# A change to a kernel

A Trainium2 kernel in raw Bass. Each change is traced through the code before it is run; then its result is given, and at the end why.

## The inputs

From the reference program:

~~~python
D_MODEL = 1024
BATCH = 1
SEQ = 256
DEPTH = 2
F32 = jnp.float32
RMS_EPS = 1e-6
NEG = -1e30
N_ATTN_HEADS = 8
ATTN_HEAD_DIM = 64
ATTN_WIDTH = N_ATTN_HEADS * ATTN_HEAD_DIM
REL_BUCKETS = 32
REL_MAX_DIST = 1024
SSD_HEADS = 24
SSD_HEAD_DIM = 64
SSD_INNER = SSD_HEADS * SSD_HEAD_DIM
SSD_GROUPS = 4
SSD_STATE = 128
SSD_CONV = 4
SSD_CHUNK = 128
SSD_XBC = SSD_INNER + 2 * SSD_GROUPS * SSD_STATE
SWA_KV_HEADS = 2
SWA_WINDOW = 128
SWA_BLOCK = 128
GDN_HEADS = 12
GDN_HEAD_DIM = 128
GDN_INNER = GDN_HEADS * GDN_HEAD_DIM
GDN_CONV = 4
GDN_CHUNK = 64
MOBA_BLOCK = 256
MOBA_TOPK = 3
MOBA_QBLOCK = 128
FFN_DIM = 2816
FFN_CONV = 3
MIX_WIDTH = SSD_INNER + ATTN_WIDTH
AB_SIZES = (SSD_INNER, SSD_XBC, SSD_HEADS, ATTN_WIDTH, SWA_KV_HEADS * ATTN_HEAD_DIM, SWA_KV_HEADS * ATTN_HEAD_DIM)
AB_COLS = sum(AB_SIZES)
AB_SPLITS = tuple(int(v) for v in np.cumsum(AB_SIZES)[:-1])
CD_COLS = sum(CD_SIZES)
CD_SPLITS = tuple(int(v) for v in np.cumsum(CD_SIZES)[:-1])
~~~

The reference program's inputs, by name, type and shape:

~~~text
x: float32 [1, 256, 1024]
c: float32 [1, 1024]
rel_bias: float32 [32, 8]
norm_w: float32 [2, 4, 1024]
ada_w: float32 [2, 1024, 6144]
ada_b: float32 [2, 6144]
ab_w_in: float32 [1, 1024, 4888]
ab_w_out: float32 [1, 2048, 1024]
ssd_conv_w: float32 [1, 4, 2560]
ssd_conv_b: float32 [1, 2560]
ssd_dt_bias: float32 [1, 24]
ssd_a_log: float32 [1, 24]
ssd_d: float32 [1, 24]
ssd_norm_w: float32 [1, 1536]
swa_sinks: float32 [1, 8]
cd_w_in: float32 [1, 1024, 7704]
cd_w_out: float32 [1, 2048, 1024]
gdn_conv_w: float32 [1, 4, 4608]
gdn_dt_bias: float32 [1, 12]
gdn_a_log: float32 [1, 12]
gdn_norm_w: float32 [1, 128]
ffn_w_up: float32 [2, 1024, 5632]
ffn_conv_w: float32 [2, 3, 5632]
ffn_conv_b: float32 [2, 5632]
ffn_w_down: float32 [2, 2816, 1024]
~~~

## The kernel

This version passes the check below. Parts that the changes do not touch are left out, as marked.

~~~python
from contextlib import ExitStack
import numpy as np
import concourse.bass as bass
from concourse import mybir
F32 = mybir.dt.float32
F32R = mybir.dt.float32r
ACT = mybir.ActivationFunctionType
ALU = mybir.AluOpType
AX = mybir.AxisListType
ds = bass.ds
P = 128
D_MODEL, SEQ = 1024, 256
DT = D_MODEL // P
# ... lines 14 to 21 left out
XBC_T, ZT, GQ_T, MIX_T = 20, 12, 36, 16
def layout():
    parts, n = {}, 0
    for name, count in (("dt0", 1), ("conv0", XBC_T), ("q0", 4), ("k0", 1), ("v0", 1), ("z0", ZT), ("out0", MIX_T),
                        ("up0", 2 * FT), ("down0", FT), ("dt1", 1), ("conv1", GQ_T), ("q1", 4), ("k1", 4), ("v1", 4),
                        ("z1", ZT), ("out1", MIX_T), ("up1", 2 * FT), ("down1", FT)):
        parts[name] = (n, count)
        n += count
    return parts, n
PARTS, UNITS = layout()
# ... lines 32 to 42 stand in the diff
    PRM[_name] = PRM_COLS
    PRM_COLS += _rows
PRM_G = -(-PRM_COLS // P)
ROW = {"dt_bias0": 0, "a_log0": 24, "d": 48, "sinks": 72, "dt_bias1": 80, "a_log1": 92}
ROW_COLS = 104
BASE = 16
LEVELS = 2
CST, CST_COLS = {}, 0
for _name, _n in (("ident", 128), ("ident_wrap", 64), ("eps", 2), ("ones", 128), ("triu", 128), ("triu_chunk", 128), ("same_chunk", 128),
                  ("keep", 128), ("keep_chunk", 64), ("level", LEVELS * 64),
                  ("ident_chunk", 64), ("pick", 255), ("four", 8), ("mod_four", 4)):
    CST[_name] = CST_COLS
    CST_COLS += _n
CST_FIRST = CST["ones"]
def constants():
    c = np.zeros((P, CST_COLS), np.float32)
    p, f = np.arange(P)[:, None], np.arange(P)[None, :]
    put = lambda name, v: c.__setitem__((slice(None), slice(CST[name], CST[name] + v.shape[1])), v)
    put("ident", np.eye(P))
# ... lines 62 to 69 left out
    for lv in range(LEVELS):
        b = BASE << lv
        m = (s // (2 * b) == t // (2 * b)) & (s // b % 2 == 0) & (t // b % 2 == 1)
        c[:, CST["level"] + lv * GC:CST["level"] + (lv + 1) * GC] = m
# ... lines 74 to 90 left out
def build(nc, w_dram, ada_dram, x_dram, prm_dram, row_dram, cst_dram, bucket_dram, rel_dram, scratch, out_dram):
    with ExitStack() as ctx:
        sem = lambda name: ctx.enter_context(nc.semaphore(name))
# ... lines 94 to 105 left out
        KB = 1024
# ... lines 107 to 112 left out
        cst = sb("cst", [P, CST_COLS])
# ... lines 114 to 117 left out
        c_cols = sb("c_cols", [P, DT])
# ... lines 119 to 124 left out
        ada_rows = sb("ada_rows", [P, 2, P], at=extra)
# ... lines 126 to 130 left out
        ada_pairs = sb("ada_pairs", [P, 2, 2, P], at=arena + 60 * KB)
        ada_sum = sb("ada_sum", [P, 2, 4, P], at=extra + 8 * KB)
        assert cursor[0] <= nc.sbuf_usable_end, (cursor[0], nc.sbuf_usable_end)
        conv0 = sb("conv0", [P, XBC_T, SEQ], at=arena)
        conv1 = sb("conv1", [P, GQ_T, SEQ], at=arena)
        convs = (conv0, conv1)
# ... lines 137 to 200 left out
        PB = [ctx.enter_context(nc.psum_tensor(f"proj{i}", [P, 512], F32)) for i in range(4)]
        AB = [ctx.enter_context(nc.psum_tensor(f"acc{i}", [P, 512], F32)) for i in range(4)]
        BANKS = PB + AB
        ada_ps = AB[3]
        def C(name, a=0, n=None, p0=0, p1=P):
            n = n or 128
            return cst[p0:p1, CST[name] + a:CST[name] + a + n]
        EPS = cst[:, CST["eps"]:CST["eps"] + 1]
        acc = lambda k: AB[k // 2][:, (k % 2) * SEQ:(k % 2 + 1) * SEQ]
        y_bank = lambda a, b: AB[2 * b + a]
# ... lines 211 to 218 left out
        ada_rows_mm, ada_copied = sem("ada_rows_mm"), sem("ada_copied")
        ada_terms, ada_added, mods_read = sem("ada_terms"), sem("ada_added"), sem("mods_read")
# ... lines 221 to 223 left out
        gain_made, g_spread, g_copied = (sem(n) for n in ("gain_made", "g_spread", "g_copied"))
# ... lines 225 to 277 left out
        before = {n: max((m for m in freed if m < n and bank_id(m) == bank_id(n)), default=None) for n in freed}
# ... lines 279 to 291 left out
        def w_half(n, a):
            if n in FIRST:
                return first_hi[:, a], first_lo[:, a], raw[:, n % 4, 4 * a:4 * a + 4]
            s = (2 * n + a) % 4
            return w_hi[:, s], w_lo[:, s], raw[:, n % 4, 4 * a:4 * a + 4]
        def ada_slots(m, count=1):
            if 8 <= m < 16:
                return (ada_first if m < 12 else ada_ssd)[:, m % 4:m % 4 + count], 16
            units_ = next(q for q in ADA_RINGS if m in q)
# ... lines 301 to 309 stand in the diff
            names.setdefault(name, len(names))
            assert len(names) <= 34
            return small[p0:p1, names[name], a:a + n]
        NORM_AT = {"y_ms": 0, "y_part": 4, "y_rms": 6, "y_inv": 8, "x_ms": 10, "x_rms": 12, "x_inv": 14, "root_table": 16, "x_part": 17}
        M = lambda name, a, n: S("norm", NORM_AT[name] + a, n)
        def bc(ap, *shape):
            return ap.broadcast_to(list(shape))
        def backwards(ap):
            return ap[:, ::-1]
        def one(ap):
            return ap.rearrange("p (a t) -> p a t", a=1)
        last_copy = {q: freed[PARTS[q][0] + PARTS[q][1] - 1][1] for q in ("k0", "v0", "z0", "k1", "v1", "z1")}
        O_BANK = (AB[3], PB[2])
        Y_BANK = (AB[2], AB[3], PB[2])
# ... lines 324 to 333 stand in the diff
        for k in range(5, 20, 4):
            ADA_AFTER["down0", k] = 52 + k - 5
        def k_tail(name, k):
            if name == "out1":
                return not 2 <= k < 14
            count = {"down0": 20}.get(name, 4)
            return k >= count if isinstance(k, int) else count <= 4
        V_BANK = (PB[0], PB[1])
        OUT_STEPS = [(g, b) for b in range(NB) for g in range(GH // 4)]
        GRAM_BANK = (PB[2], AB[3], PB[3], PB[0], PB[3], PB[0])
        SCAN_O = (PB[1], PB[2], PB[3])
        solved_bank = lambda n: PB[0] if n == 11 else AB[n % 2]
# ... lines 346 to 357 left out
        def _(sp):
            def load_w(n, i=0):
                if n >= 4:
                    sp.wait_ge(w_split, 8 * i + 2 * n - 6)
                sp.dma_start(raw[:, n % 4].rearrange("p (o a) b -> p o (a b)", o=1),
                             w_dram[:, ds(4 * i + n, 1), :]).then_inc(w_landed[n % 4], 16)
            def load_ada(m):
                slot, size = ada_slots(m)
                if 24 <= m < 36:
                    sp.wait_ge(ada_rows_mm, m // 4 - 1)
                elif 8 <= m < 16:
                    pass
                elif any(m in q and m - size in q for q in ADA_RINGS) and not 16 <= m < 24:
                    if m - size in ADA_SUMMED:
                        sp.wait_ge(ada_terms, 8 * ada_group(m - size) + 8)
                    else:
                        sp.wait_ge(ada_rows_mm, (m - size) // 4 + 1)
                sp.dma_start(slot.rearrange("p o a b -> p o (a b)"), ada_dram[:, m:m + 1, :]).then_inc(ada_mids if 8 <= m < 12 else ada_landed[m % 8], 16)
            def stream(n0, end):
                if end - n0 >= 4:
                    with sp.Fori(0, (end - n0) // 4) as i:
                        for j in range(4):
                            load_w(n0 + j, i)
                for n in range(n0 + (end - n0) // 4 * 4, end):
                    load_w(n)
# ... lines 383 to 386 left out
            sp.dma_start(cst[:, 0:CST_FIRST], cst_dram[:, 0:CST_FIRST]).then_inc(in_landed[1], 16)
            for m in range(4):
                load_ada(m)
# ... lines 390 to 392 left out
            for m in range(4, 12):
                load_ada(m)
            for half in range(2):
                for m in range(12, 16):
                    sp.dma_start(ada_slots(m)[0][:, :, 4 * half:4 * half + 4].rearrange("p o a b -> p o (a b)"),
                                 ada_dram[:, m:m + 1, 4 * half * P:4 * half * P + 4 * P]).then_inc(ada_late if half else ada_early, 16)
            for n in range(4):
                load_w(n)
# ... lines 401 to 403 left out
            sp.dma_start(cst[:, CST_FIRST:CST_COLS], cst_dram[:, CST_FIRST:CST_COLS]).then_inc(in_landed[5], 16)
# ... lines 405 to 407 left out
            n_q0, n_z0, n_out0, n_up0, n_down0, n_q1, n_out1, n_up1 = (
                PARTS[q][0] for q in ("q0", "z0", "out0", "up0", "down0", "q1", "out1", "up1"))
            stream(4, n_q0 + 2)
            for k in range(4):
                load_w(n_q0 + 2 + k)
                load_ada(16 + k)
            load_w(n_z0)
            load_w(n_z0 + 1)
            for k in range(4):
                for m in range(20 + 4 * k, 24 + 4 * k):
                    load_ada(m)
                load_w(n_z0 + 2 + k)
            stream(n_z0 + 6, n_z0 + 8)
            sp.wait_ge(s_ready, 4)
            for m in range(36, 40):
                load_ada(m)
            stream(n_z0 + 8, n_z0 + 10)
            for m in range(40, 44):
                load_ada(m)
            stream(n_z0 + 10, n_out0 + 7)
            sp.wait_ge(d_gated, 4)
            for m in range(44, 52):
                load_ada(m)
            stream(n_out0 + 7, n_up0 + 4)
            for m in range(52, 60):
                load_ada(m)
            stream(n_up0 + 4, n_down0 + 4)
            for k in range(12):
                load_w(n_down0 + 4 + k)
                if k >= 4:
                    load_ada(56 + k)
# ... lines 439 to 458 stand in the diff
            stream(n_out1 + 6, n_out1 + 9)
            for k in (0, 2, 4):
                load_ada(86 + k)
                load_ada(87 + k)
                load_w(n_out1 + 9 + k)
                load_w(n_out1 + 10 + k)
            stream(n_out1 + 15, n_up1 + 4)
            sp.wait_ge(ada_added, 92)
            for m in range(92, 96):
                load_ada(m)
# ... lines 469 to 471 left out
                sp.dma_start(out_dram[:, b, c], x[:, b, c]).then_inc(out_stored, 16)
            sp.wait_ge(out_stored, 48)
        @block.tensor
        def _(pe):
            def mm(out, a, b, start=True, stop=True):
                return pe.matmul(out, a, b, start=start, stop=stop, skip_group_check=True)
            def ada_quad(i):
                def landed():
# ... lines 480 to 486 stand in the diff
                else:
                    landed()
                if i >= 2:
                    pe.wait_ge(ada_copied, i - 1)
                for k in range(8):
# ... lines 492 to 503 stand in the diff
                for q in range(len(ADA_GROUPS[p])):
                    last = mm(bank[:, m + q:m + q + 1], ada_buffer(p)[:, q], C("ones", 0, 1))
                last.then_inc(ada_added, len(ADA_GROUPS[p]))
            def ada_with(name, k):
                if isinstance(k, int) and (name, k) in ADA_AFTER:
                    m = ADA_AFTER[name, k]
                    ada_sums(m, ADA_BANK[name])
            def project_first(n, norm):
# ... lines 512 to 534 left out
            def turn_dt(layer):
                bank = banks[PARTS[f"dt{layer}"][0]]
                pe.wait_ge(dt_copied, layer + 1)
                for b in range(NB):
                    last = mm(bank[:, SEQ + 24 * b:SEQ + 24 * b + 24], dt_rows[:, b * P:b * P + P], C("ident", 0, 24))
                last.then_inc(dt_turned, 1)
            def project(name, some=None, done=0):
                n0 = PARTS[name][0]
                def step(k, i, j):
                    if isinstance(k, int) and k < done:
                        return
                    n = n0 + j
                    if name == "up0" and isinstance(k, int) and k == 3:
                        pe.wait_ge(mods_read, 4)
                    if before[n] is not None:
                        s, at, per = freed[before[n]]
                        pe.wait_ge(s, 4 * per * i + at)
                    for a in range(2):
                        pe.wait_ge(w_split, 8 * i + 2 * n + a + 1)
                        hi, lo, _ = w_half(n, a)
                        for q in range(4):
                            t = 4 * a + q
                            for p_, (u, v) in enumerate(((hi, h_hi), (hi, h_lo), (lo, h_hi))):
                                last = mm(banks[n][:, 0:SEQ], u[:, q], v[:, t], t == 0 and p_ == 0, t == 7 and p_ == 2)
                        last.then_inc(w_used, 1)
                    if name[:-1] == "conv" and isinstance(k, int) and k == 1:
                        turn_dt(int(name[-1]))
                    ada_with(name, k)
                if some is None:
                    units(pe, name, step)
                else:
                    for k in some:
                        step(k, 0, k)
            def project_values(some):
# ... lines 569 to 574 stand in the diff
                    for a in range(2):
                        pe.wait_ge(w_split, 2 * (n0 + k) + a + 1)
                        hi, lo, _ = w_half(n0 + k, a)
                        t = 2 * k + a
                        for p_, (u, v) in enumerate(((hi, h_hi), (hi, h_lo), (lo, h_hi))):
                            for b in range(NB):
# ... lines 581 to 587 stand in the diff
                def products(k, a, b):
                    s, t = tile_at(k) if cnt == MIX_T else k, slice(b * P, b * P + P)
                    hi, lo = (w.rearrange("p a b -> p (a b)") for w in w_half(n0 + k, a)[:2])
                    mm(y_bank(a, b)[:, :], a_hi[:, s, t], hi, k == 0, False)
                    mm(y_bank(a, b)[:, :], a_lo[:, s, t], hi, False, False)
                    return mm(y_bank(a, b)[:, :], a_hi[:, s, t], lo, False, k == cnt - 1)
                def operand(k):
                    if cnt != MIX_T:
                        pe.wait_ge(g_ready, FT * (post // 2) + k + 1)
                    elif k >= 4:
                        pe.wait_ge(mix_ready, 12 * (post // 2) + k - 3)
                for k in some:
                    if k == cnt - 2:
                        for b in range(NB):
# ... lines 602 to 612 left out
                            if b == 0:
                                ada_with(name, k)
# ... lines 615 to 621 left out
                    ada_with(name, k)
                    if k == (10 if cnt == MIX_T else 16):
                        spread_gain(post)
            def spread_gain(post):
                layer, which = post // 2, 2 * (post % 2) + 1
                pe.wait_ge(gain_made, 4 * layer + which + 2)
                for k in range(DT):
                    last = mm(G_BANKS[post][k // 4][:, (k % 4) * P:(k % 4) * P + P], bc(gain[:, layer, which, k:k + 1], P, P), C("ident"))
# ... lines 630 to 641 left out
            def spread_rows(out, cols):
                for b in range(NB):
                    last = mm(out[:, b * P:b * P + P], bc(cols[:, b:b + 1], P, P), C("ident"))
                return last
            def keep_busy(post, name, count):
                n = PARTS[name][0]
                pe.wait_ge(g_copied, 2 * post + 2)
                s, at, _ = freed[before[n]]
                pe.wait_ge(s, at)
                for _ in range(count):
                    mm(banks[n][:, :], C("ident"), cst[:, 0:512])
            def attention(layer):
# ... lines 654 to 658 left out
                for h in range(AH):
# ... lines 660 to 663 left out
                    mm(AB[h % 3][:, 0:SEQ], q_[:, 0:P], k_[:, 0:SEQ])
                    mm(AB[h % 3][:, SEQ:SEQ + P], q_[:, P:2 * P], k_[:, 0:P]).then_inc(s_scored, 1)
                    if layer and h == 2:
                        gram(0, KEYS)
                    if layer == 0 and h == 2:
                        pe.wait_ge(v0_copied, 1)
                        for b in range(NB):
                            last = pe.transpose(banks[PARTS["v0"][0]][:, SEQ + b * P:SEQ + b * P + P], v_rows[:, b * P:b * P + P], C("ident"))
                        last.then_inc(v0_turned, 1)
                if layer == 0:
                    for i in range(3):
                        ada_quad(4 + i)
                        if i:
                            ada_turn(3 + i)
                        project("z0", some=(i,))
                    ada_turn(6)
                else:
# ... lines 681 to 683 left out
                    pe.wait_ge(copied, last_copy["v1"])
# ... lines 685 to 700 left out
                for h in range(AH):
# ... lines 702 to 704 left out
                    for b in range(3):
                        last = pe.transpose(AB[h % 3][:, b * P:b * P + P], scores[:, h, b * P:b * P + P], C("ident"))
# ... lines 707 to 715 left out
                    if layer == 0 and h == 3:
                        ada_quad(7)
                    if layer == 0 and h == 5:
                        project("z0", some=(3,))
                        ada_turn(7)
# ... lines 721 to 741 left out
            def ssd():
                pe.wait_ge(conv_done, XBC_T)
                def item(m):
                    if m >= 4:
                        pe.wait_ge(d_item, m - 3)
                    return AB[m % 4]
                for m in range(7):
                    bank = item(m)
                    for q in range(4):
                        t, b = 4 * (m % 3) + q, m // 3
                        src = conv0[:, t, b * P:b * P + P] if m < 6 else conv0[:, 12 + q, 0:P]
                        last = pe.transpose(bank[:, q * P:q * P + P], src, C("ident"))
                    last.then_inc(d_item_mm, 1)
                ada_quad(8)
# ... lines 756 to 770 left out
                ada_turn(8)
# ... lines 772 to 776 left out
                def decay_rows(n):
# ... lines 778 to 782 left out
                    pick = bc(four[0:64, h0 // 4 + 2 * b:h0 // 4 + 2 * b + 1], 64, P)
                    mm(AB[n % 2][:, :], pick, cum_rows[0:64, b].rearrange("p a b -> p (a b)")).then_inc(d_decay_mm, 1)
                decay_rows(0)
                for n in range(12):
# ... lines 787 to 790 left out
                    if n in (1, 3):
                        ada_quad(9 + n // 2)
                    elif n in (2, 4):
                        ada_turn(8 + n // 2)
# ... lines 795 to 812 left out
                for half in range(2):
                    for q in range(4):
                        out = PB[half][:, :].rearrange("p (g t) -> p g t", g=2)[:, :, 64 * q:64 * q + 64]
                        last = mm(out, bc(C("ident", 32 * q, 1), P, P), group_inv[:, P * half:P * half + P].rearrange("p (g t) -> p g t", g=2))
# ... lines 817 to 833 left out
            def turn_keys(n):
# ... lines 835 to 838 left out
                for q in range(4):
                    b, h = (4 * n + q) // GH, (4 * n + q) % GH
                    last = pe.transpose(AB[n % 4][:, q * P:q * P + P], conv1[:, 12 + h, b * P:b * P + P], C("ident"))
                last.then_inc(k_turned, 1)
            def turn_values(n):
# ... lines 844 to 848 left out
                for q in range(4):
                    b, h = (4 * n + q) // GH, (4 * n + q) % GH
                    last = pe.transpose(AB[(n + 2) % 4][:, q * P:q * P + P], conv1[:, 24 + h, b * P:b * P + P], C("ident"))
                last.then_inc(v_turned, 1)
            def decay_sums():
                pe.wait_ge(gate_ready, 2)
                either = [bc(C("same_chunk", j * GC, 1), P, P) for j in range(2)]
# ... lines 856 to 858 left out
            def decays(n):
# ... lines 860 to 863 left out
                for q in range(4):
                    last = mm(AB[n % 4][:, q * P:q * P + P], bc(S("da", 4 * n + q, 1), P, P), C("triu_chunk"))
                last.then_inc(g_decay_mm, 1)
            def gram(m, which):
                for w, rhs in which:
                    for q in range(8):
                        b, h = (8 * m + q) // GH, (8 * m + q) % GH
                        for j in range(2):
                            t = slice(b * P + j * GC, b * P + j * GC + GC)
                            last = mm(GRAM_BANK[2 * m + w][j * GC:j * GC + GC, q * GC:q * GC + GC], conv1[:, 12 + h, t],
                                      conv1[:, rhs + h, t])
                    last.then_inc(g_gram_mm, 1)
            def take_blocks():
                for q in range(4):
                    mm(BANKS[0][32 * q:32 * q + 32, :], C("pick", 0, 32), cst[:, 0:512])
                for c in range(BASE):
                    for q in range(4):
                        eye = C("ident").rearrange("p (j r) -> p j r", j=2)[:, :, BASE * q:BASE * q + BASE]
                        last = mm(BANKS[0][32 * q:32 * q + NS, 32 * c:32 * c + 32], sys_t[:, :, BASE * q + c], eye)
                last.then_inc(b_mm, 1)
            def return_blocks():
# ... lines 885 to 888 left out
                for u, bank in enumerate(BLOCK_BANKS):
# ... lines 890 to 894 left out
                    for i in range(4):
                        k = 4 * (u % 4) + i
                        src = (rows_ if u < 4 else cols_)[:, :, k]
                        last = pe.transpose(bank[:, i * P:i * P + P], src, C("ident"))
                    last.then_inc(b_mm, 1)
            def gdn():
# ... lines 901 to 926 left out
                def states(n):
# ... lines 928 to 934 left out
                    for q in range(4):
                        h = 4 * g + q
                        pe.wait_ge(c_state, 4 * (3 * (c - 1) + g) + (q + 1 if c > 1 else 4))
                        last = mm(BANKS[0][row_half(c), q * GD:q * GD + GD], conv1[:, 12 + h, c * GC:c * GC + GC], state[:, h])
                        mm(SCAN_O[n % 3][row_half(c + 1), q * GD:q * GD + GD], conv1[:, h, c * GC:c * GC + GC], state[:, h], q == 0, False)
# ... lines 940 to 986 left out
                for n, (g, b) in enumerate(OUT_STEPS):
                    pe.wait_ge(o_scaled, n + 1)
                    pe.wait_ge(*((o_mixed, n - 2) if n >= 3 else (c_o, 10 + n)))
                    for q in range(4):
                        last = mm(PB[1 + n % 3][:, q * P:q * P + P], o_tok[:, b, 4 * g + q], C("ident", GC, P))
# ... lines 992 to 996 left out
            for g in range(PRM_G):
                last = pe.transpose(PB[g // 4][:, (g % 4) * P:(g % 4 + 1) * P], prm_rows[:, g, :], C("ident"))
            last.then_inc(prm_turned, 1)
            pe.wait_ge(c_ready, 1)
            for i in range(4):
                ada_quad(i)
                if i in (1, 3):
                    ada_turn(i - 1)
                if i == 3:
                    continue
                if i == 0:
                    pe.wait_ge(in_landed[4], 32)
                    for v in range(2):
                        last = mm((PB[0], AB[0])[v][0:AH, 0:384], rel[0:33, :], bucket[0:33, v, :])
                    last.then_inc(vec_mm, 1)
                if i == 1:
                    pe.wait_ge(vec_copied, 1)
                    turn_x(0, 0, range(4))
                    ada_turn(1)
                    turn_x(0, 1, range(4))
                if i == 2:
                    pe.wait_ge(mods_read, 1)
            ada_turn(3)
# ... lines 1020 to 1026 left out
            ssd()
            accumulate(0, range(4, MIX_T))
            pe.wait_ge(g_copied, 2)
            for i in (11, 12):
                ada_quad(i)
            turn_x(1, 0, range(4))
            turn_x(1, 1, (0, 1))
            project_first(PARTS["up0"][0], 1)
            for i in (11, 12):
# ... lines 1036 to 1045 stand in the diff
                if k == 0:
                    pe.wait_ge(conv_taps, 3 * (XBC_T + GQ_T))
                if k < 2:
                    turn_keys(2 * k)
                    turn_keys(2 * k + 1)
                if k == 1:
                    decay_sums()
            for k in range(4):
                project("k1", some=(k,))
# ... lines 1055 to 1074 left out
            keep_busy(2, "up1", 4)
# ... lines 1076 to 1081 left out
        def _(act):
# ... lines 1083 to 1087 left out
            def ada_copy(i):
                act.wait_ge(ada_rows_mm, i + 1)
                if i >= 2:
                    act.wait_ge(ada_added, 4 * i - 4)
                act.activation(ada_rows[:, i % 2], quad_rows(i), ACT.Copy).then_inc(ada_copied, 1)
# ... lines 1093 to 1103 left out
            def stream(name, before=None, after=None, some=None):
                n0, cnt = PARTS[name]
                def step(k, i, j):
                    n = n0 + j
                    if name in POSTS:
                        if isinstance(k, int) and k >= cnt - 2:
                            return
                        round_half(n + 2, 0, i)
                        round_half(n + 2, 1, i)
                        if isinstance(k, int) and k == cnt - 3:
                            round_half(n + 3, 0)
                            round_half(n + 3, 1)
                        if isinstance(k, int) and k == (11 if cnt == MIX_T else 17):
                            gain_rows(POSTS.index(name))
                        return
                    round_half(n + 2, 0, i)
                    if n in FIRST:
                        round_half(n + 2, 1)
                    if before is not None:
                        act.wait_ge(w_used, 8 * i + 2 * n + 2)
                        act.nop(nofuse=True)
                        before(k, i, j, banks[n][:, 0:SEQ])
                    if n not in FIRST:
                        round_half(n + 2, 1, i)
                    if after is not None and j:
                        after(k - 1, i, j - 1)
                if some is None:
                    units(act, name, step)
                else:
                    for k in some:
                        step(k, 0, k)
                if after is not None:
                    after(cnt - 1, 0, cnt - 1)
# ... lines 1137 to 1169 left out
            def gain_rows(post):
                act.wait_ge(g_spread, post + 1)
                for a in range(2):
                    act.activation(G_ROWS[post][:, a], G_BANKS[post][a][:, :], ACT.Copy).then_inc(g_copied, 1)
# ... lines 1174 to 1205 left out
            def pre_norm(norm, first_unit):
# ... lines 1207 to 1214 left out
                for k in range(DT):
                    m = k // 2
                    if norm == 0 and k == 4:
                        ada_copy(2)
                        ada_copy(3)
# ... lines 1220 to 1233 left out
            def attention(layer):
                n8 = AH * layer
                if layer:
                    stream("v1", some=(3,))
                    act.wait_ge(w_used, 2 * (PARTS["v1"][0] + 4))
# ... lines 1239 to 1241 left out
                for h in range(AH):
# ... lines 1243 to 1248 left out
                    if layer == 0 and h == 2:
                        ada_copy(4)
# ... lines 1251 to 1254 left out
                if layer == 0:
                    ada_copy(5)
                    stream("z0", copy_z, some=(1,))
                    ada_copy(6)
                else:
                    stream("z1", z_to_silu, some=(0,))
                for h in range(AH):
# ... lines 1262 to 1264 left out
                    act.activation(probs_t[:, h % 4], AB[h % 3][:, 0:384], ACT.Copy).then_inc(s_copied, 1)
# ... lines 1266 to 1269 left out
                    if layer == 0 and h == 4:
                        ada_copy(7)
# ... lines 1272 to 1296 left out
            def ssd():
                flat = lambda ap: ap.rearrange("p a b -> p (a b)")
                def item(m, dst, width=512):
                    act.wait_ge(d_item_mm, m + 1)
                    act.activation(dst, AB[m % 4][:, 0:width], ACT.Copy).then_inc(d_item, 1)
# ... lines 1302 to 1305 left out
                ada_copy(8)
# ... lines 1307 to 1315 left out
                for n in range(12):
# ... lines 1317 to 1319 left out
                    else:
                        if n >= 2:
                            act.wait_ge(d_mmat, n - 1)
                        for q in range(4):
                            last = act.activation(lmat[:, n % 2, q], AB[n % 2][:, q * P:q * P + P], ACT.Relu, scale=-1.0,
# ... lines 1325 to 1327 left out
                    if n >= 6:
                        act.wait_ge(d_y_mm, n - 1)
                        act.activation(flat(cexp[:, n % 2]), AB[n % 2][:, :], ACT.Exp)
# ... lines 1331 to 1335 left out
                    if n in (1, 3):
                        ada_copy(9 + n // 2)
# ... lines 1338 to 1350 left out
            def square(n):
                if n >= 3:
                    act.wait_ge(q_summed, n - 2)
                act.activation(q_sq[:, n % 3], conv1[:, 2 * n:2 * n + 2], ACT.Square).then_inc(q_sqd, 1)
            def key_squares(n):
# ... lines 1356 to 1358 left out
                for q in range(4):
                    act.activation(k_junk[:, q], AB[n % 4][:, q * P:q * P + P], ACT.Square,
# ... lines 1361 to 1369 left out
            def decays(n):
                flat = lambda ap: ap.rearrange("p a b -> p (a b)")
                act.wait_ge(g_diff, n + 1)
                act.activation(flat(egc[:, 4 * n:4 * n + 4]), AB[n % 4][:, :], ACT.Exp)
                d_ = flat(dec[:, 4 * n:4 * n + 4])
                act.activation(d_, d_, ACT.Exp).then_inc(g_decay, 1)
            def gdn():
# ... lines 1377 to 1417 left out
                for n, (g, b) in enumerate(OUT_STEPS):
                    if n in (2, 3):
                        stream("out1", some=(n - 2,))
# ... lines 1421 to 1433 left out
            def mixer(layer):
# ... lines 1435 to 1440 left out
                else:
                    act.wait_ge(conv_done, XBC_T + GQ_T)
                    keys = copy_unit(ACT.Copy, lambda k: att_k[:, k])
                    for k in range(4):
                        stream("q1", query, some=(k,))
# ... lines 1446 to 1452 left out
                    for k in range(4):
                        stream("k1", keys, some=(k,))
# ... lines 1455 to 1466 left out
                    for k in range(3):
                        decays(2 * k)
                        decays(2 * k + 1)
                        stream("v1", some=(k,))
# ... lines 1471 to 1477 left out
            act.activation(c_cols[:, :], prm[:, PRM["c"]:PRM["c"] + 8], ACT.Silu).then_inc(c_ready, 1)
            ada_copy(0)
            mean_squares(0)
            ada_copy(1)
            pre_norm(0, PARTS["dt0"][0])
            mixer(0)
            post_norm(0)
            pre_norm(1, PARTS["up0"][0])
            ada_copy(11)
            ada_copy(12)
            up(0)
# ... lines 1489 to 1494 stand in the diff
            up(1)
            stream("down1")
            post_norm(3)
        @block.vector
        def _(dve):
            chain = [0]
            def link(ins):
                chain[0] += 1
# ... lines 1503 to 1512 left out
            def ada_term(m, k, i=0):
                p = ada_group(m)
                count = len(ADA_GROUPS[p])
                dst, w, c_ = ada_buffer(p)[:, 0:count], ada_slots(m, count)[0][:, :, k], c_cols[:, k:k + 1]
                if k == 0:
                    for q in range(count):
                        dve.wait_ge(ada_landed[(m + q) % 8], 16 * (m // 8) + 8 * i)
                    if p >= 2:
                        dve.wait_ge(ada_added, ADA_GROUPS[p - 2][-1] + 1 + 4 * i)
# ... lines 1522 to 1525 left out
            def stream(name, work=None, after=None, some=None):
                n0, cnt = PARTS[name]
                def step(k, i, j):
                    n = n0 + j
                    halves = [lambda a=a: split_half(n + 2, a, i) for a in range(2)]
                    if name in POSTS and isinstance(k, int) and k >= cnt - 2:
                        return
                    if name in POSTS and isinstance(k, int) and k == cnt - 3:
                        halves += [lambda a=a: split_half(n + 3, a) for a in range(2)]
                    if name in ADA_WITH and not k_tail(name, k):
                        if name == "down0":
                            m, t = ADA_WITH[name] + j // 4 * 4, 2 * (j % 4)
# ... lines 1538 to 1543 left out
                        m, t = ADA_WITH[name] + j // 2 * 2 - 2 * (name[:-1] == "out"), 4 * (j % 2)
# ... lines 1545 to 1558 left out
                    if name == "up0" and isinstance(k, int) and k == 1:
                        read_mods(44, 52, PB[2])
                        make_gain(0, 3, 4)
                    if name == "down1" and isinstance(k, int) and k == 3:
                        read_mods(92, 96, PB[2])
# ... lines 1564 to 1581 left out
            def read_dt(layer):
# ... lines 1583 to 1587 left out
                r0 = ROW[f"dt_bias{layer}"]
                b_ = bc(rows[:, r0:r0 + heads].rearrange("p (a b) -> p a b", a=1), P, 2, heads)
                if layer:
                    link(dve.tensor_copy(two("bx"), v[:, :, 0:heads]))
                dve.tensor_tensor(two("dtx"), v[:, :, layer * heads:(layer + 1) * heads], b_, ALU.add).then_inc(dt_read, 1)
            def conv(layer):
                dst, base, cnt = convs[layer], layer * XBC_T, (XBC_T, GQ_T)[layer]
                def work(k, i, j, ps, halves):
                    dve.wait_ge(conv_first, base + k + 1)
                    taps(lambda t: dst[:, ds(k, 1), t], lambda tap: prm[:, ds(PRM[f"conv{layer}_w"] + tap * cnt + k, 1)],
                         lambda t: one(ps[:, t]), 4, conv_taps, 3 * (base + k), halves)
                    if isinstance(k, int) and k == 1:
                        read_dt(layer)
                stream(f"conv{layer}", work)
            def up(layer):
                base = 2 * FT * layer
                def work(k, i, j, ps, halves):
                    half, s = j % 2, j // 2 % 2
                    y = (yv if half else yg)[:, s]
                    col = half * FT + 2 * i + j // 2
                    dve.wait_ge(up_first, base + k + 1)
                    taps(lambda t: y[:, t], lambda tap: prm[:, ds(PRM["up_w"] + (3 * layer + tap) * 2 * FT + col, 1)],
                         lambda t: ps[:, t], 3, up_taps, 2 * (base + k), halves)
                    if half:
# ... lines 1612 to 1622 left out
            def read_mods(a, b, bank):
                dve.wait_ge(ada_added, b)
                m = mods[:, :, :, :].rearrange("p l s k -> p (l s k)")
                dve.tensor_tensor(m[:, a:b], bank[:, a:b], prm[:, PRM["ada_b"] + a:PRM["ada_b"] + b], ALU.add).then_inc(mods_read, 1)
            def first_mods(half):
                k = slice(4 * half, 4 * half + 4)
                two = lambda ap: ap.rearrange("p (s k) -> p s k", s=2)[:, :, k]
                dve.wait_ge(ada_added, 8 * half + 8)
                dve.tensor_tensor(mods[:, 0, 0:2, k], two(PB[3][:, 0:16]), two(prm[:, PRM["ada_b"]:PRM["ada_b"] + 16]), ALU.add).then_inc(mods_read, 1)
                dve.wait_ge(mods_read, half + 1)
                dve.scalar_tensor_tensor(gain[:, 0, 0, k], mods[:, 0, 1, k], 1.0, prm[:, PRM["norm"] + 4 * half:PRM["norm"] + 4 * half + 4],
                                         ALU.add, ALU.mult).then_inc(gain_made, 1)
            def make_gain(layer, which, mods_at):
                dve.wait_ge(mods_read, mods_at)
# ... lines 1637 to 1645 left out
            def late_gains(name):
                if name == "down0":
                    read_mods(52, 72, PB[0])
                    make_gain(1, 0, 5)
                    make_gain(1, 1, 5)
                elif name == "out1":
                    read_mods(80, 92, PB[1])
                    make_gain(1, 2, 7)
            def post_norm(post):
# ... lines 1655 to 1663 left out
                dve.wait_ge(g_copied, 2 * post + 2)
# ... lines 1665 to 1678 left out
            def unit_x(norm, b):
                dve.wait_ge(x_root, 2 * norm + b + 1)
                link(dve.reciprocal(M("x_inv", b, 1), M("x_rms", b, 1)))
                dve.tensor_scalar(diag[:, b], C("ident"), M("x_inv", b, 1), None, ALU.mult).then_inc(x_diag, 1)
# ... lines 1683 to 1711 left out
            def attention(layer):
# ... lines 1713 to 1715 left out
                for h in range(AH):
                    dve.wait_ge(s_scored, n8 + h + 1)
                    dve.tensor_tensor_reduce(scores[:, h, 0:SEQ], AB[h % 3][:, 0:SEQ], biases[layer][:, h], 1.0, -3e38, ALU.add, ALU.max,
                                             S("max", h, 1)).then_inc(s_biased, 1)
                    dve.tensor_tensor_reduce(scores[:, h, SEQ:384], AB[h % 3][:, SEQ:384], biases[layer][:, h, P:SEQ], 1.0, -3e38, ALU.add, ALU.max,
# ... lines 1721 to 1725 left out
                sink = bc(rows[:, ROW["sinks"]:ROW["sinks"] + 8].rearrange("p (a b) -> p a b", a=1), P, 2, 8)
# ... lines 1727 to 1733 left out
                else:
                    systems(0)
                    stream("v1", some=(3,))
# ... lines 1737 to 1762 left out
            def gates(layer):
# ... lines 1764 to 1781 left out
                a_ = bc(S("a", 0, heads).rearrange("p (a b) -> p a b", a=1), P, 2, heads)
                dve.scalar_tensor_tensor(two("da"), two("dt"), -1.0, a_, ALU.mult, ALU.mult).then_inc(gate_ready, 1)
            def ssd():
# ... lines 1785 to 1790 left out
                for b in range(NB):
                    heads = xs_tok[:, b].rearrange("p (h d) -> p h d", h=24)
                    dve.wait_ge(d_item, 3 * b + 3)
                    link(dve.tensor_tensor(heads, heads, bc(S("dt", 24 * b, 24).rearrange("p (h d) -> p h d", d=1), P, 24, 64),
# ... lines 1795 to 1799 left out
                dve.tensor_tensor(xd[:, :].rearrange("p (h d) -> p h d", h=24), xs_tok[:, 0].rearrange("p (h d) -> p h d", h=24),
                                  bc(S("tail", 0, 24).rearrange("p (h d) -> p h d", d=1), P, 24, 64), ALU.mult).then_inc(d_xd, 1)
# ... lines 1802 to 1805 left out
                for b in range(NB):
                    dve.tensor_tensor(cum_rows[0:64, b], bc(cum_t[0:64, b:b + 1].bitcast(F32), 64, 4, P),
                                      bc(C("mod_four", 0, 4, 0, 64).rearrange("p (a t) -> p a t", t=1), 64, 4, P), ALU.mult).then_inc(d_rows, 1)
                dve.wait_ge(d_item, 9)
                stream("z0", some=(4,))
                def diff(n):
# ... lines 1812 to 1815 left out
                    for q in range(4):
                        last = dve.tensor_scalar(lmat[:, n % 2, q], AB[n % 2][:, q * P:q * P + P], S("cum", 24 * b + h0 + q, 1), 0.0,
                                                 ALU.subtract, ALU.min)
                    last.then_inc(d_diff, 1)
                def weights(n):
# ... lines 1821 to 1824 left out
                    for g in range(h0 // HPG, (h0 + 3) // HPG + 1):
                        q = slice(max(HPG * g - h0, 0), min(HPG * g + HPG - h0, 4))
                        one = (P, q.stop - q.start, P)
                        if b:
                            dve.tensor_tensor(cexp[:, n % 2, q], cexp[:, n % 2, q], bc(conv0[:, 16 + g:17 + g, P:2 * P], *one), ALU.mult)
                        last = dve.tensor_tensor(mmat[:, n % 2, q], lmat[:, n % 2, q], bc(cb[:, b, g:g + 1], *one), ALU.mult)
# ... lines 1831 to 1844 left out
                for b in range(NB):
                    link(dve.tensor_tensor(cb[:, b], cb[:, b], bc(one(C("triu")), P, SSD_G, P), ALU.mult))
# ... lines 1847 to 1875 left out
            stack = lambda ap, n: bc(ap.rearrange("p (s d) -> p s d", d=1), ap.shape[0], ap.shape[1], n)
# ... lines 1877 to 1883 left out
            def keys(n):
# ... lines 1885 to 1887 left out
                dve.tensor_tensor(k_tok[:, b, h:h + 4], AB[n % 4][:, :].rearrange("p (a d) -> p a d", a=4),
# ... lines 1889 to 1894 left out
            def value_tiles(n):
# ... lines 1896 to 1898 left out
                dve.tensor_tensor(v_tok[:, b, h:h + 4], AB[(n + 2) % 4][:, :].rearrange("p (a d) -> p a d", a=4),
                                  stack(S("k_len", 4 * n, 4), GD), ALU.mult).then_inc(v_copied, 1)
            def decays(n):
                keep = bc(C("keep_chunk", 0, GC).rearrange("p (a d) -> p a d", a=1), P, 4, GC)
                dve.wait_ge(g_decay_mm, n + 1)
                ps = AB[n % 4][:, :].rearrange("p (a d) -> p a d", a=4)
# ... lines 1905 to 1912 left out
            def invert_blocks(first, end):
# ... lines 1914 to 1916 left out
                for k in range(first, end):
# ... lines 1918 to 1920 left out
                    link(dve.tensor_tensor(tmp, bc(m_[:, :, below, k:k + 1], *shape), bc(block_inv[:, :, k:k + 1, cols], *shape), ALU.mult))
# ... lines 1922 to 1944 left out
            def gdn():
                def scale_chunks(first, b):
                    t = conv1[:, first:first + GH, b * P:b * P + P]
# ... lines 1948 to 2058 left out
                stream("out1", some=(0,))
# ... lines 2060 to 2065 left out
                stream("out1", some=(1,))
# ... lines 2067 to 2069 left out
                o_rest(5)
            def mixer(layer):
                stream(f"dt{layer}")
                conv(layer)
                dve.wait_ge(dt_read, layer + 1)
                if layer == 0:
                    stream("q0")
                if layer:
                    for k in range(4):
# ... lines 2079 to 2084 stand in the diff
                            for n in range(4):
                                keys(n)
                    for k in range(4):
                        stream("k1", some=(k,))
                        if k == 0:
                            keys(4)
                            keys(5)
                        else:
                            if k == 1:
                                scaled_beta()
                            value_tiles(2 * k - 2)
                            value_tiles(2 * k - 1)
                    for k in range(3):
# ... lines 2098 to 2104 stand in the diff
                if layer == 0:
                    stream("v0")
                    attention(0)
                    ssd()
                    read_mods(16, 44, PB[3])
                    for which_ in range(1, 3):
                        make_gain(0, which_, 3)
                else:
                    attention(1)
# ... lines 2114 to 2121 left out
            for v in range(2):
                last = dve.tensor_copy(bias_vec[0:AH, v], (PB[0], AB[0])[v][0:AH, 0:384])
# ... lines 2124 to 2134 left out
            stream("down0")
            post_norm(1)
            pre_norm(2, PARTS["dt1"][0])
# ... lines 2138 to 2141 left out
            stream("down1")
# ... lines 2143 to 2191 left out
        both = np.stack([unit_columns(w, 0, FT), unit_columns(w, FT * P, FT)], axis=2)
# ... lines 2193 to 2219 left out
~~~

## The check

Each version is built for the chip and then run in the instruction-level simulator with its race detector on. The run must end, and the outputs must be finite and agree with the reference within bounds. A version can fail by a data race, a semaphore race, a deadlock, NaN or inf, wrong values, a read of memory that it has not written, or a refusal by the build. The simulator fills memory that was never written with NaN and refuses most reads of bytes that still belong to an earlier tile.

## Change 1, to the kernel above

~~~diff
--- before.py
+++ after.py
@@ -32,11 +32,12 @@
 ADA_UNITS = 2 * 6 * DT
 FIRST = tuple(PARTS[q][0] for q in ("up0", "dt1", "up1"))
 ADA_QUADS = 13
-ADA_WITH = {"down0": 52, "q1": 72, "k1": 76, "out1": 80, "down1": 92}
-ADA_GROUPS = [range(m, m + 4) for m in range(52, 72, 4)] + [range(m, m + 2) for m in range(72, ADA_UNITS, 2)]
+QUAD_AT = [4 * _i for _i in range(ADA_QUADS)] + [72, 76]
+ADA_WITH = {"down0": 52, "out1": 80, "down1": 92}
+ADA_GROUPS = [range(m, m + 4) for m in range(52, 72, 4)] + [range(m, m + 2) for m in range(80, ADA_UNITS, 2)]
 ADA_SUMMED = range(4 * ADA_QUADS, ADA_UNITS)
 ADA_MID = (*range(20, 24), *range(28, 32))
-ADA_RINGS = {range(0, 16): 8, range(16, 36): 4, range(36, 44): 4, range(44, 72): 8, range(72, 80): 4, range(80, 92): 6, range(92, 96): 8}
+ADA_RINGS = {range(0, 16): 8, range(16, 36): 4, range(36, 44): 4, range(44, 80): 8, range(80, 92): 6, range(92, 96): 8}
 PRM, PRM_COLS = {}, 0
 for _name, _rows in (("c", 8), ("ada_b", 96), ("norm", 64), ("conv0_w", 80), ("conv0_b", 20), ("ssd_norm", 12),
                      ("conv1_w", 144), ("gdn_norm", 1), ("up_w", 264), ("up_b", 88)):
@@ -301,9 +302,9 @@
             size = ADA_RINGS[units_]
             ring = ada_long if size == 8 else ada_out1 if size == 6 else ada_ssd if units_[0] == 36 else ada_mid if m in ADA_MID else ada_first
             return ring[:, m % size:m % size + count], size
-        quad_rows = lambda i: (PB[2 - i % 2] if i < 4 else PB[2] if i > 10 else PB[3] if i > 6 else PB[2] if i == 5 else AB[3])[:, P * (i % 2 + 1):P * (i % 2 + 2)]
-        ada_column = lambda i: (0, 8, 4, 12)[i] if i < 4 else 4 * i
-        ada_buffer = lambda p: (ada_pairs if 72 <= ADA_GROUPS[p][0] < 92 else ada_sum)[:, p % 2]
+        quad_rows = lambda i: PB[0][:, 2 * P + P * (i % 2):3 * P + P * (i % 2)] if i > 12 else (PB[2 - i % 2] if i < 4 else PB[2] if i > 10 else PB[3] if i > 6 else PB[2] if i == 5 else AB[3])[:, P * (i % 2 + 1):P * (i % 2 + 2)]
+        ada_column = lambda i: (0, 8, 4, 12)[i] if i < 4 else 2 * P + QUAD_AT[i] if i > 12 else 4 * i
+        ada_buffer = lambda p: (ada_pairs if 80 <= ADA_GROUPS[p][0] < 92 else ada_sum)[:, p % 2]
         ada_group = lambda m: next(p for p, q in enumerate(ADA_GROUPS) if m in q)
         names = {}
         def S(name, a=0, n=48, p0=0, p1=P):
@@ -324,10 +325,8 @@
         POSTS = ("out0", "down0", "out1", "down1")
         G_BANKS = ((PB[0], PB[1]), (PB[1], PB[3]), (PB[0], PB[3]), (PB[1], PB[3]))
         G_ROWS = (g_low, g_low, g_high, g_low)
-        ADA_BANK = {"down0": PB[0], "q1": PB[3], "k1": PB[3],
-                    "v1": PB[3], "out1": PB[1], "down1": PB[2]}
-        ADA_AFTER = {("down0", 20): 68, ("q1", 3): 72,
-                     ("k1", 1): 74, ("k1", 3): 76, ("v1", 1): 78, ("down1", 3): 92, ("down1", 4): 94}
+        ADA_BANK = {"down0": PB[0], "out1": PB[1], "down1": PB[2]}
+        ADA_AFTER = {("down0", 20): 68, ("down1", 3): 92, ("down1", 4): 94}
         for k in (5, 7, 9, 11, 13, 14):
             ADA_AFTER["out1", k] = 80 + k // 2 * 2 - 4
         ADA_AFTER["out1", 14] = 90
@@ -439,20 +438,16 @@
             for k in range(8, 12):
                 load_w(n_down0 + 8 + k)
                 load_ada(60 + k)
-            stream(n_down0 + 20, n_q1 - 20)
+            stream(n_down0 + 20, n_down0 + 22)
+            for m in range(72, 76):
+                load_ada(m)
+            stream(n_down0 + 22, n_down0 + 25)
+            for m in range(76, 80):
+                load_ada(m)
+            stream(n_down0 + 25, n_q1 - 20)
             sp.wait_ge(x_ready, 6)
             hankel_load(1)
-            for m in range(72, 76):
-                stream(n_q1 - 20 + 4 * (m - 72), n_q1 - 16 + 4 * (m - 72))
-                load_ada(m)
-            stream(n_q1 - 4, n_q1 + 4)
-            stream(n_q1 + 4, n_q1 + 7)
-            for m in (76, 77):
-                load_ada(m)
-            load_w(n_q1 + 7)
-            for m in (78, 79):
-                load_ada(m)
-            stream(n_q1 + 8, n_out1 + 6)
+            stream(n_q1 - 20, n_out1 + 6)
             sp.wait_ge(c_o, 12)
             for m in range(80, 86):
                 load_ada(m)
@@ -480,7 +475,7 @@
                     if i in (2, 3):
                         pe.wait_ge((ada_mids, ada_late)[i - 2], 64)
                         return
-                    for m in range(4 * i, 4 * i + 4):
+                    for m in range(QUAD_AT[i], QUAD_AT[i] + 4):
                         pe.wait_ge(ada_landed[m % 8], 16 * (m // 8 + 1 - (m >= 16)))
                 if i == 3:
                     pe.wait_ge(ada_early, 64)
@@ -492,12 +487,12 @@
                     if i == 3 and k == 4:
                         landed()
                     for j in range(4):
-                        last = mm(quad_rows(i)[32 * j:32 * j + 32, :], bc(c_cols[:, k:k + 1], P, 32), ada_slots(4 * i + j)[0][:, 0, k],
+                        last = mm(quad_rows(i)[32 * j:32 * j + 32, :], bc(c_cols[:, k:k + 1], P, 32), ada_slots(QUAD_AT[i] + j)[0][:, 0, k],
                                   k == 0, k == 7)
                 last.then_inc(ada_rows_mm, 1)
             def ada_turn(i):
-                pe.wait_ge(ada_copied, 13 if i > 10 else i + 1)
-                mm((PB[2] if i > 10 else PB[3])[:, ada_column(i):ada_column(i) + 4], ada_rows[:, i % 2], cst[:, CST["ident"]:CST["ident"] + P:32]).then_inc(ada_added, 4)
+                pe.wait_ge(ada_copied, 15 if i > 12 else 13 if i > 10 else i + 1)
+                mm((PB[0] if i > 12 else PB[2] if i > 10 else PB[3])[:, ada_column(i):ada_column(i) + 4], ada_rows[:, i % 2], cst[:, CST["ident"]:CST["ident"] + P:32]).then_inc(ada_added, 4)
             def ada_sums(m, bank):
                 p = ada_group(m)
                 pe.wait_ge(ada_terms, 8 * p + 8)
@@ -569,6 +564,7 @@
                 n0, cnt = PARTS["v1"]
                 for k in some:
                     if k == 0:
+                        pe.wait_ge(mods_read, 6)
                         for n in (n0, n0 + 1):
                             s, at, _ = freed[before[n]]
                             pe.wait_ge(s, at)
@@ -581,7 +577,6 @@
                                 last = mm(V_BANK[b][:, :], v[:, t, b * P:b * P + P], u.rearrange("p a b -> p (a b)"),
                                           t == 0 and p_ == 0, t == 7 and p_ == 2)
                         last.then_inc(w_used, 1)
-                    ada_with("v1", k)
             def accumulate(post, some):
                 name = POSTS[post]
                 n0, cnt = PARTS[name]
@@ -1036,10 +1031,14 @@
                 ada_turn(i)
             project("up0", done=2)
             accumulate(1, range(FT))
-            keep_busy(1, "dt1", 4)
+            pe.wait_ge(g_copied, 4)
+            for i in (13, 14):
+                ada_quad(i)
             turn_x(2, 0, range(4))
             turn_x(2, 1, (0, 1))
             project_first(PARTS["dt1"][0], 2)
+            for i in (13, 14):
+                ada_turn(i)
             project("conv1", done=1)
             for k in range(4):
                 project("q1", some=(k,))
@@ -1489,6 +1488,8 @@
             stream("down0")
             post_norm(1)
             pre_norm(2, PARTS["dt1"][0])
+            ada_copy(13)
+            ada_copy(14)
             mixer(1)
             post_norm(2)
             pre_norm(3, PARTS["up1"][0])
@@ -2079,6 +2080,7 @@
                         stream("q1", some=(k,))
                         if k == 0:
                             gates(1)
+                            read_mods(72, 80, PB[0][:, 2 * P:4 * P])
                         elif k == 1:
                             decay_sums()
                         elif k == 3:
@@ -2098,7 +2100,6 @@
                         decays(2 * k)
                         decays(2 * k + 1)
                         stream("v1", some=(k,))
-                    read_mods(72, 80, PB[3])
                     query_lengths()
                 else:
                     stream("k0")
~~~

### Trace

1. Hunks in order.
 - Tables: `QUAD_AT` adds quads 13 and 14 at units 72 and 76; `ADA_WITH` loses q1 and k1; `ADA_GROUPS` drops 72..79; ring `range(44, 80)` has size 8.
 - Lambdas: `quad_rows` for i > 12 lies in PB[0] columns 256..511; `ada_column` is 2P + 72 or 2P + 76; `ada_pairs` begins at unit 80.
 - `ADA_BANK`, `ADA_AFTER`: q1, k1 and v1 entries removed.
 - SP: units 72..79 load during the down0 and conv1 weight stream; later streams are merged.
 - PE: `landed`, `ada_quad` and `ada_turn` indices; `mods_read` 6 awaited in `project_values`; v1 sums removed; `keep_busy(1, ...)` replaced by quads 13 and 14, with turns after `project_first`.
 - ACT: `ada_copy(13)` and `ada_copy(14)` after `pre_norm(2)`.
 - DVE: `read_mods(72, 80, ...)` moves to q1 k = 0 and reads PB[0].

2. Groups and counts. There are five groups of four (p = 0..4), then p = 5..12 for 80..95. `ada_terms` rises 8 per group with no hole. `ada_added` reaches 52 from thirteen quads, 72 after down0, 80 after turns 13 and 14, 92 after out1. So `read_mods(72, 80)`, `read_mods(80, 92)` and SP's `wait_ge(ada_added, 92)` all count right. For p = 5 the buffer guard is 68, for p = 6 it is 72, for p = 7 it is 82, which is the previous pair in that slot. For p = 11 (unit 92) it is 90. `mods_read` counts 1, 2, 3, 4, 5 (52..71), 6 (72..79), 7, so `make_gain(1, 2, 7)` still fits.

3. Landing counts. Semaphore 0 receives units 0, 16, 24, 32, 40, 48, 56, 64, 72, because 8 went to `ada_mids`. That is nine loads, 144, and the wait is `16 * (9 + 1 - 1)` = 144. Unit 76 on semaphore 4 gives 144 too. Load 72 waits `ada_terms` 8 * 3 + 8 = 32 and load 76 waits 40. Those terms waited for 64..71 to land, so two loads never share a semaphore in flight. The skill's warning on shared DMA semaphores is kept.

4. Can SP block? With UNITS counted, n_down0 = 99, dt1 = 121, n_q1 = 158, n_out1 = 182. Load 72 follows weight 120 and needs terms from down0 steps 12..15, whose splits reach k = 17. Load 76 follows weight 123, which waits w_split 240, i.e. k = 20, split at step 18. Terms of 68..71 end at step 19, which splits k = 21 and dt1 (weight 121), both loaded already. No cycle appears. `stream(138, 188)` has 50 units: twelve trips of four, then 186 and 187; it covers the same units as before.

5. Quads and copies. Quad 13 waits `ada_copied` 12, quad 14 waits 13; both were met by quads 0..12. ACT waits `ada_rows_mm` 14 and 15, and `ada_added` 48 and 52, which are turns 11 and 12, the last readers of those `ada_rows` halves. Could `ada_copy(13)` read PB[0] while quad 14 writes it? ACT issues it after `pre_norm(2)`, which works on the `turn_x(2, ...)` results; PE issues these after quad 14, and the skill says matmuls complete in order. The pair is ordered as far as the printed lines go.

6. Columns. Quad 13 takes 384..511, quad 14 takes 256..383. Turn 13 writes 328..331, inside quad 14's rows, but `pe.wait_ge(ada_copied, 15 ...)` comes first. Turn 14 writes 332..335. `PB[0][:, 2 * P:4 * P]` sliced 72:80 gives 328..335, matching. A later `start` matmul in columns 0..255 clears bits, not data. Full-bank writes through `V_BANK` come behind `mods_read` 6. The values survive.

7. Who else reads PB[0] when quad 13 begins? `ADA_BANK["down0"]` is PB[0], and the reader is `read_mods(52, 72, PB[0])` in `late_gains("down0")`. It waits `ada_added` 72, which PE produces at `("down0", 20): 68`, among the last two units of `accumulate(1, ...)`. After accumulate PE issues `pe.wait_ge(g_copied, 4)` and quad 13. `g_copied` 4 comes from ACT's `gain_rows`, fed by `spread_gain` at k = 16, before the last sums. It says nothing of `mods_read` 5. The landings of 72..79 hang on `ada_terms` 40 and weight splits, all before that read. `ada_copied` 12 is older still.

8. Is another wait hidden? Part of `accumulate`'s tail and the call site of `late_gains` are left out. Still, the read must follow the sum at k = 20, and no printed wait makes PE wait for it before quad 13. Previously the next matmuls there were `keep_busy(1, "dt1", 4)`; `n % 4` for unit 121 would give PB[1], a mapping that up0's `k == 3` wait for PB[2] fits. Later projections need h, hence `make_gain(1, 0, 5)`, hence the read; the quads need only `c_cols` and weights. So PE writes columns 384..511 of PB[0] while DVE may read columns 52..71 of it: different bytes, same bank, all quadrants. The skill's PSUM page says a TensorE write and a VectorE read of one bank and quadrant collide even at disjoint columns, and that semaphores must guard by bank. The code itself does so at `if i == 2: pe.wait_ge(mods_read, 1)`, where the later turn writes columns 4..7 and the read takes 0..3 and 8..11.

9. The new read at q1 k = 0. DVE has split unit 160 by then if step n splits n + 2, so PE can run on through unit 160 of q1 before `mods_read` 6, which only `project_values` awaits. Whether a q1 or k1 unit uses PB[0] depends on the bank table, which is left out; the old sums kept in PB[3] across k1 show it is not plain `n % 4` there. This is a second possible collision of the same kind, unproved.

10. Remaining: `ada_long` now holds 72..79 until the quads. Its address is left out, so an alias with `hankel_load(1)` or norm buffers cannot be judged. `c_cols` stays live as before. Matmul operands are SBUF, outputs PSUM, each within one bank, all legal.

11. Weighing. Counts, columns, landings and the SP order agree. The unguarded place is PB[0] between DVE's read of 52..71 and PE's quads 13 and 14, with the q1 read behind it. The forecast is a PSUM bank conflict reported as a data race; the left-out accumulate tail and call site keep some chance of a pass.

Verdict before the run: it fails with a data race (chance of passing: 36 in 100).

### Result

The version failed with a data race.

~~~text
PsumBankConflict: PSUM bank conflict (core 0): DVE READ(proj0) and the earlier PE WRITE(proj0) both use PSUM bank 0, partitions 0-31, and nothing orders them: the earlier instruction is PE instruction #3214 and engine DVE is only synchronized with PE instructions through #3197.
Prior Instruction I-3361 :  PE Matmult out=[dt.float32@proj0_set+384:[[512, 32], [1, 128]]] in=[dt.float32@ada_long_68_set+128:[[8192, 128], [1, 128]], dt.float32@c_cols_60_set+1:[[8, 128], [0, 32]]] start_tensor_calc=False stop_tensor_calc=False tile_size=(128, 32) tile_position=(0, 0) 
Current Instruction I-9851 : DVE TensorTensor wait:S[ada_added]>=72 out=[dt.float32@mods_58_set+52:[[96, 128], [1, 20]]] in=[dt.float32@proj0_set+52:[[512, 128], [1, 20]], dt.float32@prm_56_set+60:[[896, 128], [1, 20]]] op=AluOpType.add  update:S[mods_read]++1
~~~

## Trying a fix

Steps 7 and 8 found it: DVE's `read_mods(52, 72, PB[0])`, waiting `ada_added` 72, is unordered with quad 13's PE write #3214 at proj0+384. PE needs `mods_read` 5 first. Step 9's second read likely repeats this; it moves before q1, with PE awaiting 6.

~~~diff
--- before.py
+++ after.py
@@ -1033,4 +1033,5 @@
             accumulate(1, range(FT))
             pe.wait_ge(g_copied, 4)
+            pe.wait_ge(mods_read, 5)
             for i in (13, 14):
                 ada_quad(i)
@@ -1041,4 +1042,5 @@
                 ada_turn(i)
             project("conv1", done=1)
+            pe.wait_ge(mods_read, 6)
             for k in range(4):
                 project("q1", some=(k,))
@@ -2077,9 +2079,9 @@
                     stream("q0")
                 if layer:
+                    read_mods(72, 80, PB[0][:, 2 * P:4 * P])
                     for k in range(4):
                         stream("q1", some=(k,))
                         if k == 0:
                             gates(1)
-                            read_mods(72, 80, PB[0][:, 2 * P:4 * P])
                         elif k == 1:
                             decay_sums()
~~~

`mods_read` 5 completes the first read before quad 13; DVE was synchronized only through #3197 there, so that read needs no quad. After `conv(1)` DVE has consumed every conv1 bank, and PE stops before q1 until count 6, so the second read meets no projection. Counts stay unchanged. Moving the read ahead of the q1 stream avoids a cycle over weight slots. The left-out `ada_long` address and bank table remain the risk. Chance of passing: 80 in 100.

The patched version passed the check.

The run confirms that the three edits together pass the check; the patched version was not run on a chip. The `mods_read` 5 wait cures the reported pair. It gives up overlap: the quads, which need only `c_cols` and weights, now stand behind the read. The q1 guard was not tested alone and rests on left-out bank and rounding lines, as does the forecast's weight-slot cycle. It leaves `project_values`' wait for 6 redundant.

## Why change 1 failed

The deciding rule is in the PSUM page of the Trainium skill: two engines must be kept apart by bank and quadrant, not by columns. A semaphore that orders another bank's reader, as `g_copied` 4 does for `G_BANKS[1]`, does not order this one.

In the passing kernel no quad wrote there; likely the next PB[0] writes waited for activations that need `make_gain(1, 0, 5)`, though the bank table is left out.

On a chip (not run) overlap raises `PSUM_COLLISION` and can corrupt the read, by the PSUM page.

The trace in hindsight. Steps 7 and 8 decided it and hold: step 7 found that no printed wait covers the read, and step 8 added the bank rule. Step 8's doubt about the unseen tail and call site is settled by the message.

Step 9 rested on the left-out bank table and stays unproved: no run tested the q1 read alone. The patched version reads after `conv(1)` and before q1, with PE waiting for `mods_read` 6 there. Step 10 left the address of `ada_long` open; the patched version, which keeps those loads, shows no alias that the simulator objects to.

To carry over. When matmuls that depend only on early operands are moved into a PSUM bank, find the earlier reads and writes of that bank by other engines in the quadrants that the matmuls write, and check that the waits before the first new matmul cover those very accesses, even when the columns differ.
